# A change to a kernel

A Trainium2 kernel in Tile for eight cores. Each change is traced through the code before it is run; then its result is given, and at the end why.

## The inputs

From the reference program:

~~~python
D_MODEL = 1024
BATCH = 1
SEQ = 256
DEPTH = 4
MEM_LEN = 256
N_MIXERS = 3
MIX_W = 3 * D_MODEL // 4
XATTN_HEADS = 4
XATTN_W = D_MODEL - MIX_W
XATTN_HD = XATTN_W // XATTN_HEADS
DA_HD = 64
DA_HEADS = MIX_W // (2 * DA_HD)
Q_BLOCK = 128
N_BUCKETS = 32
MAX_DISTANCE = 128
HG_DK = 128
HG_HEADS = MIX_W // HG_DK
HG_DV = MIX_W // HG_HEADS
HG_CHUNK = 64
CONV_W = 3
D_FF = ((8 * D_MODEL // 3 + 255) // 256) * 256
LN_EPS = 1e-5
ALPHA = (2 * DEPTH) ** 0.25
BETA = (8 * DEPTH) ** -0.25
N_ATTN = (DEPTH + 2) // 3
N_HGRN = (DEPTH + 1) // 3
N_CONV = DEPTH // 3
ATTN_IN = 3 * MIX_W + XATTN_W
HGRN_IN = 5 * MIX_W + XATTN_W
CONV_IN = 3 * MIX_W + XATTN_W
kernel_name = 'hybrid_diffattn_hgrn2_shortconv_encoder'
_drawn_inputs = setup_float32
def setup_float32(seed: int = 0) -> dict:
    key = jax.random.key(0)
    ks = jax.random.split(key, 18)
    def nrm(k, shape, scale):
        return jax.random.normal(k, shape, jnp.float32) * scale
    return {
        'x': nrm(ks[0], (BATCH, SEQ, D_MODEL), 1.0),
        'mem': nrm(ks[1], (BATCH, MEM_LEN, D_MODEL), 1.0),
        'rel_bias': nrm(ks[2], (N_BUCKETS, DA_HEADS), 0.5),
        'attn_w_in': nrm(ks[3], (N_ATTN, D_MODEL, ATTN_IN), D_MODEL ** -0.5),
        'attn_lambda': nrm(ks[4], (N_ATTN, 4, DA_HD), 0.1),
        'attn_subln': 1.0 + nrm(ks[5], (N_ATTN, 2 * DA_HD), 0.02),
        'hgrn_w_in': nrm(ks[6], (N_HGRN, D_MODEL, HGRN_IN), D_MODEL ** -0.5),
        'hgrn_lower_bound': 1.0 + nrm(ks[7], (DEPTH, 2, MIX_W), 0.1),
        'hgrn_norm': 1.0 + nrm(ks[8], (N_HGRN, MIX_W), 0.02),
        'conv_w_in': nrm(ks[9], (N_CONV, D_MODEL, CONV_IN), D_MODEL ** -0.5),
        'conv_w': nrm(ks[10], (N_CONV, CONV_W, MIX_W), CONV_W ** -0.5),
        'mem_w_kv': nrm(ks[11], (DEPTH, D_MODEL, 2 * XATTN_W), D_MODEL ** -0.5),
        'w_o': nrm(ks[12], (DEPTH, D_MODEL, D_MODEL), BETA * D_MODEL ** -0.5),
        'ln_gain': 1.0 + nrm(ks[13], (DEPTH, 2, D_MODEL), 0.02),
        'ln_bias': nrm(ks[14], (DEPTH, 2, D_MODEL), 0.02),
        'ffn_w_up': nrm(ks[15], (DEPTH, D_MODEL, 2 * D_FF), D_MODEL ** -0.5),
        'ffn_conv': nrm(ks[16], (DEPTH, CONV_W, 2 * D_FF), CONV_W ** -0.5),
        'ffn_w_down': nrm(ks[17], (DEPTH, D_FF, D_MODEL), BETA * D_FF ** -0.5),
    }
def setup_float32(seed=0):
    import zlib
    import numpy as np
    out = dict(_drawn_inputs(seed))
    spreads = {}
    factors = {'attn_subln': 8.0, 'hgrn_lower_bound': 8.0, 'hgrn_norm': 25.421}
    for name, (base, spread) in spreads.items():
        noise = np.random.default_rng([zlib.crc32(name.encode()), seed]).standard_normal(out[name].shape)
        drawn = base * np.exp(spread * noise) if base else spread * noise
        out[name] = __import__('jax').numpy.asarray(drawn.astype(out[name].dtype))
    for name, factor in factors.items():
        out[name] = (out[name] * factor).astype(out[name].dtype)
    return out
def setup_inputs():
    return {k: jnp.asarray(v).astype(jnp.bfloat16) for k, v in setup_float32(0).items()}
~~~

## The kernel

This version passes the check below. Parts that the changes do not touch are left out, as marked.

~~~python
import math
import numpy as np
import ml_dtypes
import concourse.bass as bass
from concourse import mybir
BF = mybir.dt.bfloat16
F32 = mybir.dt.float32
A = mybir.AluOpType
AF = mybir.ActivationFunctionType
X = mybir.AxisListType.X
ALL = ("core_a", "core_b", "hbm")
GROUPS = [list(range(8))]
ALPHA = 8.0 ** 0.25
EPS = 1e-5
KINDS = [0, 1, 2, 0]
LB = ml_dtypes.bfloat16
def input_shard_spec():
    return {
        "mem_w_kv": (None, None, ALL),
        "w_o": (None, None, ALL),
        "ffn_w_down": (None, None, ALL),
    }
def _onehot_rel():
    rel = np.arange(511) - 255
    n = np.abs(rel)
    nf = np.maximum(n, 1).astype(np.float32)
    large = 8 + (np.log(nf / np.float32(8)) / np.float32(math.log(16.0)) * np.float32(8)).astype(np.int32)
    large = np.minimum(large, 15)
    b = np.where(rel > 0, 16, 0) + np.where(n < 8, n, large)
    oh = np.zeros((32, 512), np.float32)
    oh[b, np.arange(511)] = 1.0
    return oh
def _segment_matrices():
    g = np.zeros((128, 2, 2, 7, 128), np.float32)
    for lvl, h in ((1, 64), (2, 32), (3, 16), (4, 8)):
        for t in range(128):
            base = t // (2 * h) * 2 * h
            m = base + h
            if t >= m:
                g[m:t + 1, 0, :, lvl, t] = 1
                g[m:t, 1, :, lvl, t] = 1
            else:
                g[t + 1:m, 0, :, lvl, t] = 1
                g[t:m, 1, :, lvl, t] = 1
    for t in range(128):
        g[t + 1:, 0, 0, 0, t] = 1
        g[:t + 1, 0, 1, 0, t] = 1
        g[t:, 1, 0, 0, t] = 1
        g[:t, 1, 1, 0, t] = 1
        b = t // 8 * 8
        if t >= b + 4:
            g[b + 4:t + 1, 0, :, 5, t] = 1
            g[b + 4:t, 1, :, 5, t] = -1
        else:
            g[t + 1:b + 4, 0, :, 5, t] = -1
            g[t:b + 4, 1, :, 5, t] = 1
    g[:, :, :, 6] = -g[:, :, :, 5]
    return g.reshape(128, 2 * 2 * 896)
def _diag_masks():
    m = np.zeros((128, 6, 32), np.float32)
    for p in range(128):
        s = p % 32
        for t in range(32):
            if s // 16 == 0 and t // 16 == 1:
                m[p, 0, t] = 1
            if s // 16 == 1 and t // 16 == 0:
                m[p, 3, t] = 1
            if s // 16 == t // 16:
                if s % 16 < 8 <= t % 16:
                    m[p, 1, t] = 1
                if t % 16 < 8 <= s % 16:
                    m[p, 4, t] = 1
            if s // 8 == t // 8:
                if s <= t:
                    m[p, 2, t] = 1
                if s >= t:
                    m[p, 5, t] = 1
    return m.reshape(128, 192)
def _core_table():
    c = np.zeros((8, 128, 4, 96), np.float32)
    for r in range(8):
        for half in range(2):
            for d in range(64):
                c[r, half * 64 + d, r // 2, d] = 1
            for e in range(32):
                c[r, half * 64 + (r % 2) * 32 + e, r // 2, 64 + e] = 1
    return c.reshape(8, 128, 384)
def kernel(tc, ins, outs):
    nc = tc.nc
    ve, se, te, gp, sy = nc.vector, nc.scalar, nc.tensor, nc.gpsimd, nc.sync
# ... lines 91 to 93 left out
    ins = {k: v[tuple(slice(None) for _ in v.shape)] for k, v in ins.items()}
    from contextlib import ExitStack
    with ExitStack() as st:
        pool = st.enter_context(tc.sbuf_pool(name="sb", bufs=1))
        pp = st.enter_context(tc.psum_pool(name="ps", bufs=1))
        dp = st.enter_context(tc.tile_pool(name="dr", bufs=1, space=bass.MemoryType.DRAM))
        cnt = [0]
        def T(shape, dt=BF, tag=None, bufs=None, name=None):
            cnt[0] += 1
            kw = {}
            if tag is not None:
                kw["tag"] = tag
                if bufs is not None:
                    kw["bufs"] = bufs
            return pool.tile(shape, dt, name=name or f"t{cnt[0]}", **kw)
        def PS(shape=(128, 512)):
            cnt[0] += 1
            return pp.tile(list(shape), F32, name=f"p{cnt[0]}", tag="b", bufs=6)
        def PT():
            cnt[0] += 1
            return pp.tile([128, 1024], BF, name=f"q{cnt[0]}", tag="bt", bufs=2)
        def const(arr, name, dt=BF):
            t = nc.inline_tensor(arr.astype(LB) if dt == BF else arr.astype(np.float32), name=name)
            s = T(list(arr.shape), dt, name="c_" + name)
            gp.dma_start(out=s[:], in_=t[:])
            return s
        xmin = T([128, 2, 2, 1024], tag="big", bufs=2)
        xin, memin = xmin[:, 0], xmin[:, 1]
        sy.dma_start(out=xin, in_=ins["x"][0].rearrange("(b p) c -> p b c", p=128))
        eye = np.eye(128, dtype=np.float32)
        ident = const(eye, "ident")
        win = [None] * 4
        wo = [None] * 4
        wox = [None] * 4
        wup = [None] * 4
        wdn = [None] * 4
# ... lines 130 to 140 left out
        def load_wo(l):
            wo[l] = T([128, 6, 128], tag="wo", bufs=2)
            sy.dma_start(out=wo[l][:], in_=ins["w_o"][l, 0:768, :].rearrange("(r p) c -> p r c", p=128))
            wox[l] = T([128, 2, 128], tag="wox", bufs=2)
            for r in range(8):
                sy.dma_start(out=wox[l][r * 16:(r + 1) * 16],
                             in_=ins["w_o"][l, 768 + r * 32:768 + (r + 1) * 32, :].rearrange("(a p) c -> p a c", p=16))
        def load_ffn(l):
            wup[l] = T([128, 8, 704], tag="wup", bufs=2)
            for j in range(2):
                sy.dma_start(out=wup[l][:, :, j * 352:(j + 1) * 352],
                             in_=ins["ffn_w_up"][l, :, bass.ds(pid * 352 + j * 2816, 352)].rearrange("(k p) c -> p k c", p=128))
            wdn[l] = T([128, 8, 3, 128], tag="wdn", bufs=2)
            src = ins["ffn_w_down"][l].rearrange("(r q) c -> q r c", r=8)
            sy.dma_start(out=wdn[l][:, :, 0:2, :], in_=src[0:256].rearrange("(p i) r c -> p r i c", i=2))
            sy.dma_start(out=wdn[l][0:96, :, 2, :], in_=src[256:352])
        load_win(0)
        sy.dma_start(out=memin, in_=ins["mem"][0].rearrange("(b p) c -> p b c", p=128))
        wkv = T([128, 4, 8, 64], tag="oall", bufs=2)
        sy.dma_start(out=wkv[:], in_=ins["mem_w_kv"].rearrange("l (p k) c -> p l k c", k=8))
        rows = T([32, 128])
        ve.memset(rows[:], 0.0)
        gp_pid = gp.partition_id()
        gp_hd = gp_pid % 6
        gp.dma_start(out=rows[0:8], in_=ins["ln_gain"].rearrange("l j c -> (l j) c")[:, bass.ds(gp_pid * 128, 128)])
        gp.dma_start(out=rows[8:16], in_=ins["ln_bias"].rearrange("l j c -> (l j) c")[:, bass.ds(gp_pid * 128, 128)])
        gp.dma_start(out=rows[16:24], in_=ins["hgrn_lower_bound"].rearrange("l j c -> (l j) c")[:, bass.ds(gp_hd * 128, 128)])
        gp.dma_start(out=rows[24:25], in_=ins["hgrn_norm"][:, bass.ds(gp_hd * 128, 128)])
        gp.dma_start(out=rows[25:27], in_=ins["attn_subln"])
        gp.dma_start(out=rows[27:30], in_=ins["conv_w"][0][:, bass.ds(gp_hd * 128, 128)])
        lnrows = T([16, 1024])
        gp.dma_start(out=lnrows[0:8], in_=ins["ln_gain"].rearrange("l j c -> (l j) c"))
        gp.dma_start(out=lnrows[8:16], in_=ins["ln_bias"].rearrange("l j c -> (l j) c"))
        cvrows = T([24, 352])
        for j in range(2):
            gp.dma_start(out=cvrows[j * 12:(j + 1) * 12],
                         in_=ins["ffn_conv"].rearrange("l t c -> (l t) c")[:, bass.ds(gp_pid * 352 + j * 2816, 352)])
        relcol = T([32, 1])
        gp.dma_start(out=relcol[:], in_=ins["rel_bias"][:, bass.ds(gp_hd, 1)], allow_slow_non_contiguous=True)
        lamrow = T([128, 2, 4, 64])
        gp.dma_start(out=lamrow[:], in_=ins["attn_lambda"].rearrange("n a d -> (n a d)").partition_broadcast(128))
        oneh = const(_onehot_rel(), "onehot")
        anti = const(eye[::-1].copy(), "anti")
        coretab = nc.inline_tensor(_core_table().astype(LB), name="coretab")
        csel = T([128, 4, 96])
        gp.dma_start(out=csel[:], in_=coretab[bass.ds(gp_pid, 1)].rearrange("a p c -> p (a c)"))
        dmask = const(_diag_masks(), "dmask")
        identf = const(eye, "identf", F32)
        gmat = const(_segment_matrices(), "gmat")
        load_wo(0)
        load_ffn(0)
        ones_d = T([128, 128])
        ve.memset(ones_d[:], 1.0 / 1024)
        ones_e = T([128, 128])
        ve.memset(ones_e[:], 1.0 / 128)
        one11 = T([1, 1], F32)
        ve.memset(one11[:], 1.0)
        eps1 = T([128, 2], F32)
        ve.memset(eps1[:, 0:1], EPS)
        ve.memset(eps1[:, 1:2], EPS * 128)
        zeros = T([128, 256])
        ve.memset(zeros[:], 0.0)
        msr = T([33, 256])
# ... lines 204 to 209 left out
        xT = T([128, 8, 256], tag="z", bufs=2)
        memT = T([128, 8, 256], tag="zsq", bufs=1)
        def transpose_in(dst, src, major):
            for b in range(2):
                pt = PT()
                for k in range(8):
                    s = src[:, b, k::8] if major else src[:, b, k * 128:(k + 1) * 128]
                    te.transpose(pt[:, k * 128:(k + 1) * 128], s, ident[:])
                (ve.tensor_copy if b == 0 else se.copy)(dst[:, :, b * 128:(b + 1) * 128],
                                                        pt[:].rearrange("p (k s) -> p k s", k=8))
        transpose_in(xT, xin, False)
        prm = T([128, 32], F32)
        pt = PT()
        te.transpose(pt[:, 0:32], rows[:], ident[0:32, 0:32])
        ve.tensor_copy(prm[:], pt[:, 0:32])
        lnT = T([128, 8, 16], F32)
        pt = PT()
# ... lines 227 to 230 left out
        pt = PT()
# ... lines 232 to 252 left out
        bvd = dp.tile([1, 512], BF, name="bvd")
        gp.dma_start(out=bvd[:], in_=bv[:])
        biasT = T([128, 2, 256])
# ... lines 256 to 272 left out
        xown = T([128, 2, 128])
        sy.dma_start(out=xown[:], in_=ins["x"][0][:, bass.ds(pid * 128, 128)].rearrange("(b p) c -> p b c", p=128))
        res = T([128, 256], F32, tag="res", bufs=2)
        pt = PT()
        for b in range(2):
            te.transpose(pt[:, b * 128:(b + 1) * 128], xown[:, b, :], ident[:])
        ve.tensor_scalar(res[:], pt[:, 0:256], ALPHA, None, A.mult)
        def allgather(dst, src, pattern="R p f -> S p R f", **kw):
            with tc.collective(replica_groups=GROUPS, shared_outs=[dst], sems=1) as cc:
                (recv,) = cc.sems
                inc = cc.remote_dma_broadcast_einops(dst, src, remote_sem=recv, repeat=pattern, **kw)
                cc.wait_inc(recv, inc, acquire=[dst])
        def prep_weights(w, C, l, j):
            corr = T([33, C], tag=f"corr{C}", bufs=2)
            for c0 in range(0, C, 512):
                c1 = min(C, c0 + 512)
                p = PS()
                for k in range(8):
                    te.matmul(p[0:33, 0:c1 - c0], lhsT=gb[l, j][:, k, :], rhs=w[:, k, c0:c1], start=(k == 0), stop=(k == 7))
                se.copy(corr[:, c0:c1], p[0:33, 0:c1 - c0])
            for k in range(8):
                ve.tensor_scalar(w[:, k, :], w[:, k, :], lnT[:, k, 2 * l + j:2 * l + j + 1], None, A.mult)
            return corr
        def stats(z):
            zsq = T([128, 8, 256], tag="zsq", bufs=1)
            se.activation(zsq[:, 0:3], z[:, 0:3], AF.Square)
            ve.tensor_tensor(zsq[:, 3:8], z[:, 3:8], z[:, 3:8], A.mult)
            p = PS()
            for k in range(8):
                te.matmul(p[:, 0:256], lhsT=ones_d[:], rhs=z[:, k], start=(k == 0), stop=(k == 7))
            for k in range(8):
                te.matmul(p[:, 256:512], lhsT=ones_d[:], rhs=zsq[:, k], start=(k == 0), stop=(k == 7))
            mean = T([128, 256], F32, tag="mean", bufs=2)
            se.copy(mean[:], p[:, 0:256])
            ve.tensor_copy(msr[0:1], p[0:1, 0:256])
            msq = T([128, 256], F32, tag="msq", bufs=1)
            se.activation(msq[:], p[:, 0:256], AF.Square)
            var = T([128, 256], F32, tag="var", bufs=1)
            ve.tensor_tensor(var[:], p[:, 256:512], msq[:], A.subtract)
            ve.tensor_scalar(var[:], var[:], 0.0, None, A.max)
            lnv = T([128, 256], F32, tag="lnv", bufs=1)
            se.activation(lnv[:], var[:], AF.Ln, bias=eps1[:, 0:1])
            se.activation(msr[32:33], lnv[32:33], AF.Exp, scale=0.5)
            rstd = T([128, 256], F32, tag="rstd", bufs=2)
            se.activation(rstd[:], lnv[:], AF.Exp, scale=-0.5)
            return mean, rstd
        def rstd_cols(rstd):
            p = PS()
            for b in range(2):
                te.matmul(p[:, b:b + 1], lhsT=rstd[0:1, b * 128:(b + 1) * 128], rhs=one11[:], start=True, stop=True)
            rc = T([128, 2], F32, tag="rc", bufs=2)
            ve.tensor_copy(rc[:], p[:, 0:2])
            return rc
        def residual(zown, mean, rstd, idx):
            t = T([128, 256], F32, tag="rt", bufs=2)
            ve.tensor_tensor(t[:], zown[:], mean[:], A.subtract)
            ve.tensor_tensor(t[:], t[:], rstd[:], A.mult)
            r = T([128, 256], F32, tag="res", bufs=2)
            ve.tensor_scalar(r[:], t[:], ag_own[:, idx:idx + 1], ag_own[:, 8 + idx:9 + idx], A.mult, A.add)
            return r
        def proj_t(dst, w, c0, c1, z, corr):
            n = 8 if corr is None else 9
            for k in range(8):
                te.matmul(dst, lhsT=w[:, k, c0:c1], rhs=z[:, k], start=(k == 0), stop=(k == n - 1))
            if corr is not None:
                te.matmul(dst, lhsT=corr[:, c0:c1], rhs=msr[:], start=False, stop=True)
# ... lines 339 to 344 left out
        def scaled(dst, src, rstd, s=1.0):
# ... lines 346 to 351 left out
        def transpose_w(w_tiles, dst):
            pt = PT()
            for b in range(2):
                for k in range(2):
                    te.transpose(pt[:, k * 256 + b * 128:k * 256 + (b + 1) * 128], w_tiles[b][:, k * 128:(k + 1) * 128], ident[:])
            ve.tensor_copy(dst[:, 0], pt[:, 0:256])
            se.copy(dst[:, 1], pt[:, 256:512])
        def rms_rstd(oT, e):
# ... lines 360 to 393 left out
        def xattn(l, c0, z, rstd, corr, dst):
# ... lines 395 to 404 left out
            sm = T([128, 2], F32, tag="xsm", bufs=1)
            pr = T([128, 2, 256], tag="xpr", bufs=1)
            for b in range(2):
                se.activation(pr[:, b], s[:, b * 256:(b + 1) * 256], AF.Exp, bias=nm[:, b:b + 1], accum_out=sm[:, b:b + 1])
            rs = T([128, 2], F32, tag="xrs", bufs=1)
            ve.reciprocal(rs[:], sm[:])
            for b in range(2):
# ... lines 412 to 416 left out
                te.matmul(o[0:32, 0:256], lhsT=vx[:, l, m, :], rhs=wt[:, m], start=(m == 0), stop=(m == 1))
            xo = T([32, 256], tag="xo", bufs=2)
            se.copy(xo[:], o[0:32, 0:256])
            allgather(dst, xo[:], "R (a p) f -> S (R p) a f", sizes={"a": 2, "p": 16})
        def diff_attn(l, z, rstd, rc, corr):
            n = l // 3
            w = win[l]
# ... lines 424 to 441 left out
            for m in range(2):
                s = PS()
                for b in range(2):
                    te.matmul(s[:, b * 256:(b + 1) * 256], lhsT=anti[:], rhs=biasT[:, b], start=True, stop=False)
                    te.matmul(s[:, b * 256:(b + 1) * 256], lhsT=qT[m * 64:(m + 1) * 64, b * 128:(b + 1) * 128],
                              rhs=kT[m * 64:(m + 1) * 64], start=False, stop=True)
                nm = T([128, 2], F32, tag="nm", bufs=2)
# ... lines 449 to 471 left out
        def short_conv(l, z, rstd, corr):
            w = win[l]
            ps2 = PS()
            proj_t(ps2[:, 0:256], w, 128, 256, z, corr)
            proj_t(ps2[:, 256:512], w, 256, 384, z, corr)
            gbp = PS()
            proj_t(gbp[:, 0:256], w, 0, 128, z, corr)
            gc = T([128, 256], F32, tag="cgc", bufs=1)
            ve.tensor_tensor(gc[:], ps2[:, 0:256], rstd[:], A.mult)
            hh = T([128, 256], F32, tag="chh", bufs=1)
            ve.tensor_tensor(hh[:], ps2[:, 256:512], rstd[:], A.mult)
            ve.tensor_tensor(cpad[:, 1:257], gc[:], hh[:], A.mult)
            gbt = T([128, 256], F32, tag="cgb", bufs=1)
            ve.tensor_tensor(gbt[:], gbp[:, 0:256], rstd[:], A.mult)
            t = T([128, 256], F32, tag="ct", bufs=1)
            ve.tensor_scalar(t[:], cpad[:, 0:256], prm[:, 27:28], None, A.mult)
            ve.scalar_tensor_tensor(t[:], cpad[:, 1:257], prm[:, 28:29], t[:], A.mult, A.add)
            ve.scalar_tensor_tensor(t[:], cpad[:, 2:258], prm[:, 29:30], t[:], A.mult, A.add)
            om = T([128, 256], tag="om", bufs=2)
            ve.tensor_tensor(om[:], t[:], gbt[:], A.mult)
            return om
# ... lines 493 to 514 left out
        def hgrn(l, z, rstd, rc, corr):
# ... lines 516 to 527 left out
            rch = T([128, 2], F32, tag="rch", bufs=1)
            ve.tensor_scalar(rch[:], rc[:], 0.5, None, A.mult)
            th = T([128, 2, 256], F32, tag="hth", bufs=1)
            for b in range(2):
                se.activation(th[:, b], fz[b][:, 0:256], AF.Tanh, scale=rch[:, b:b + 1])
            qr = T([128, 256], F32, tag="hq", bufs=1)
            ve.tensor_tensor(qr[:], qg[:, 0:256], rstd[:], A.mult)
            gr = T([128, 256], F32, tag="hg", bufs=1)
            ve.tensor_tensor(gr[:], qg[:, 256:512], rstd[:], A.mult)
            qs = T([128, 256], tag="hqs", bufs=1)
            se.activation(qs[:], qr[:], AF.Silu)
            gs = T([128, 256], F32, tag="hgs", bufs=1)
            se.activation(gs[:], gr[:], AF.Silu)
            vd = T([128, 2, 128], tag="v", bufs=1)
            for b in range(2):
                se.mul(vd[:, b], ip[:, b * 128:(b + 1) * 128], rc[:, b:b + 1])
# ... lines 544 to 552 left out
                ve.tensor_tensor(kk[:, b], lb1, sg[:, b], A.subtract)
            ve.tensor_scalar(f[:], f[:], 4.6e-5, None, A.max)
            lf = T([128, 2, 256], tag="hlf", bufs=1)
            se.activation(lf[:], f[:], AF.Ln)
            pt = PT()
            for d in range(2):
                for b in range(2):
                    te.transpose(pt[:, d * 256 + b * 128:d * 256 + (b + 1) * 128], kk[:, b, d * 128:(d + 1) * 128], ident[:])
            kT = T([128, 2, 256], tag="hkT", bufs=1)
            ve.tensor_copy(kT[:].rearrange("p d t -> p (d t)"), pt[:, 0:512])
            E = T([128, 2, 2, 7, 128], tag="hE", bufs=1)
            for d in range(2):
                for b in range(2):
                    for c0, c1 in ((0, 512), (512, 896)):
                        p = PS()
                        g0 = (d * 2 + b) * 896
                        te.matmul(p[:, 0:c1 - c0], lhsT=lf[:, b, d * 128:(d + 1) * 128], rhs=gmat[:, g0 + c0:g0 + c1], start=True, stop=True)
                        se.activation(E[:, d, b].rearrange("p l t -> p (l t)")[:, c0:c1], p[:, 0:c1 - c0], AF.Exp)
            M = E
            for d in range(2):
                hi, lo = (qs[:], kT[:, d]) if d == 0 else (kT[:, d], qs[:])
# ... lines 574 to 578 left out
                            def v3(a):
                                return a.rearrange("p (n u h) -> p u n h", u=2, h=h)[:, half]
# ... lines 581 to 606 left out
                                      start=True, stop=True, tile_position=(0, j * 32))
            dm = T([128, 2, 6, 32], F32, tag="hdm", bufs=1)
            for b in range(2):
                ve.tensor_tensor(dm[:, b], dgv[:, b], dmask[:].rearrange("p (l t) -> p l t", l=6), A.mult)
            ds_ = T([128, 2, 32], F32, tag="hds", bufs=1)
            ve.reduce_sum(ds_[:], dm[:].rearrange("p b l t -> p b t l"), axis=X)
            aT = T([128, 2, 256], tag="wT", bufs=1)
# ... lines 614 to 624 left out
            om = T([128, 256], tag="om", bufs=2)
            ve.tensor_tensor(om[:], t[:], gs[:], A.mult)
            return om
        z = xT
        mean = rstd = rc = corr = None
        for l in range(4):
            kind = KINDS[l]
            nb = 5 if kind == 1 else 3
            if l > 0:
                corr = prep_weights(win[l], nb * 128 + 64, l - 1, 1)
            corr_u = prep_weights(wup[l], 704, l, 0)
            dg = T([128, 3, 2, 3, 128], tag="diag", bufs=1)
            for i in range(3):
                pc = 96 if i == 2 else 128
                for j in range(2):
                    for t in range(3):
                        c = j * 12 + l * 3 + t
                        ve.tensor_scalar(dg[0:pc, i, j, t], ident[0:pc], cvT[0:pc, i, c:c + 1], None, A.mult)
            if l > 0:
                mean, rstd = stats(z)
                rc = rstd_cols(rstd)
                res = residual(zown, mean, rstd, 2 * (l - 1) + 1)
            xall = T([128, 2, 256], tag="xall", bufs=2)
            oall = T([128, 8, 256], tag="oall", bufs=2)
            xattn(l, nb * 128, z, rstd, corr, xall[:])
            if kind == 0:
                om = diff_attn(l, z, rstd, rc, corr)
            elif kind == 1:
                om = hgrn(l, z, rstd, rc, corr)
            else:
                om = short_conv(l, z, rstd, corr)
            allgather(oall[:], om[:])
            if l < 3:
                load_win(l + 1)
                load_wo(l + 1)
                load_ffn(l + 1)
            p = PS()
            for a in range(2):
                te.matmul(p[:, 0:256], lhsT=wox[l][:, a], rhs=xall[:, a], start=(a == 0), stop=False)
            for r in range(6):
                te.matmul(p[:, 0:256], lhsT=wo[l][:, r], rhs=oall[:, r], start=False, stop=(r == 5))
            zb = T([128, 256], tag="zb", bufs=2)
            ve.tensor_tensor(zb[:], p[:, 0:256], res[:], A.add)
            zown = T([128, 256], F32, tag="zown", bufs=2)
            ve.tensor_tensor(zown[:], p[:, 0:256], res[:], A.add)
            z2 = T([128, 8, 256], tag="z", bufs=2)
            allgather(z2[:], zb[:])
            mean, rstd = stats(z2)
            res = residual(zown, mean, rstd, 2 * l)
            up = upad[0]
            gall = T([128, 3, 8, 256], tag="big", bufs=2)
            for i in range(3):
                pc = 96 if i == 2 else 128
                pu = PS()
                pv = PS()
# ... lines 680 to 687 left out
                        te.matmul(pv[0:pc, j * 256:(j + 1) * 256], lhsT=dg[0:pc, i, j, t, 0:pc], rhs=up[0:pc, i * 2 + j, t:t + 256],
                                  start=(t == 0), stop=(t == 2))
                sa = T([128, 256], F32, tag="sa", bufs=2)
                se.activation(sa[0:pc], pv[0:pc, 0:256], AF.Silu)
                gt = T([128, 256], tag="gt", bufs=3)
                ve.tensor_tensor(gt[0:pc], sa[0:pc], pv[0:pc, 256:512], A.mult)
                allgather(gall[0:pc, i], gt[0:pc])
            if l < 3:
                p = PS()
                for i in range(3):
                    pc = 96 if i == 2 else 128
                    for r in range(8):
                        te.matmul(p[:, 0:256], lhsT=wdn[l][0:pc, r, i], rhs=gall[0:pc, i, r], start=(i == 0 and r == 0), stop=(i == 2 and r == 7))
                zb = T([128, 256], tag="zb", bufs=2)
                ve.tensor_tensor(zb[:], p[:, 0:256], res[:], A.add)
                zown = T([128, 256], F32, tag="zown", bufs=2)
                ve.tensor_tensor(zown[:], p[:, 0:256], res[:], A.add)
                z = T([128, 8, 256], tag="z", bufs=2)
                allgather(z[:], zb[:])
        gfin = T([128, 2, 1024], tag="oall", bufs=2)
        gp.dma_start(out=gfin[:, 0], in_=ins["ln_gain"][3, 1].partition_broadcast(128))
        gp.dma_start(out=gfin[:, 1], in_=ins["ln_bias"][3, 1].partition_broadcast(128))
# ... lines 710 to 726 left out
        for b in range(2):
# ... lines 728 to 730 left out
            mv = T([128, 2], F32, tag="mv", bufs=2)
            ve.bn_aggr(mv[:], st6[:])
            ln = T([128, 1], F32, tag="fl", bufs=2)
            se.activation(ln[:], mv[:, 1:2], AF.Ln, bias=eps1[:, 0:1])
            rf = T([128, 1], F32, tag="fr", bufs=2)
            se.activation(rf[:], ln[:], AF.Exp, scale=-0.5)
            o1 = T([128, 8, 128], F32, tag="hE", bufs=1)
# ... lines 738 to 743 left out
~~~

## The check

Each version is built for the chip and then run in the instruction-level simulator with its race detector on. The run must end, and the outputs must be finite and agree with the reference within bounds. A version can fail by a data race, a semaphore race, a deadlock, NaN or inf, wrong values, a read of memory that it has not written, or a refusal by the build. The simulator fills memory that was never written with NaN and refuses most reads of bytes that still belong to an earlier tile. Tile gives a tile its slot at its first write; tiles of one tag take their slots in the order in which the code first writes them, while other ready work may be reordered; a deadlock over slots is found when the kernel is built.

## Change 1, to the kernel above

~~~diff
--- before.py
+++ after.py
@@ -14,6 +14,7 @@
 EPS = 1e-5
 KINDS = [0, 1, 2, 0]
 LB = ml_dtypes.bfloat16
+LNEXP = "natural_log_exp_and_others"
 def input_shard_spec():
     return {
         "mem_w_kv": (None, None, ALL),
@@ -55,7 +56,7 @@
             g[t + 1:b + 4, 0, :, 5, t] = -1
             g[t:b + 4, 1, :, 5, t] = 1
     g[:, :, :, 6] = -g[:, :, :, 5]
-    return g.reshape(128, 2 * 2 * 896)
+    return np.concatenate([np.concatenate([g[:, d, 0, 0], g[:, d, 1, 0], g[:, d, 0, 1:].reshape(128, 768)], 1) for d in range(2)], 1)
 def _diag_masks():
     m = np.zeros((128, 6, 32), np.float32)
     for p in range(128):
@@ -76,6 +77,11 @@
                 if s >= t:
                     m[p, 5, t] = 1
     return m.reshape(128, 192)
+def _pick():
+    a = np.zeros((16, 2, 128), np.float32)
+    a[0::2, 0] = 1
+    a[1::2, 1] = 1
+    return a
 def _core_table():
     c = np.zeros((8, 128, 4, 96), np.float32)
     for r in range(8):
@@ -117,11 +123,20 @@
             s = T(list(arr.shape), dt, name="c_" + name)
             gp.dma_start(out=s[:], in_=t[:])
             return s
+        sep = se.partition_id()
+        sep_hd = sep % 6
+        se.preload_act_table_set(LNEXP)
         xmin = T([128, 2, 2, 1024], tag="big", bufs=2)
         xin, memin = xmin[:, 0], xmin[:, 1]
         sy.dma_start(out=xin, in_=ins["x"][0].rearrange("(b p) c -> p b c", p=128))
         eye = np.eye(128, dtype=np.float32)
-        ident = const(eye, "ident")
+        cpk = const(np.concatenate([eye, eye[::-1], _diag_masks()], 1), "cpk")
+        ident, anti, dmask = cpk[:, 0:128], cpk[:, 128:256], cpk[:, 256:448]
+        relcol = T([32, 1])
+        gp_pid = gp.partition_id()
+        gp_hd = gp_pid % 6
+        gp.dma_start(out=relcol[:], in_=ins["rel_bias"][:, bass.ds(gp_hd, 1)], allow_slow_non_contiguous=True)
+        oneh = const(_onehot_rel(), "onehot")
         win = [None] * 4
         wo = [None] * 4
         wox = [None] * 4
@@ -142,15 +157,14 @@
             wo[l] = T([128, 6, 128], tag="wo", bufs=2)
             sy.dma_start(out=wo[l][:], in_=ins["w_o"][l, 0:768, :].rearrange("(r p) c -> p r c", p=128))
             wox[l] = T([128, 2, 128], tag="wox", bufs=2)
-            for r in range(8):
-                sy.dma_start(out=wox[l][r * 16:(r + 1) * 16],
-                             in_=ins["w_o"][l, 768 + r * 32:768 + (r + 1) * 32, :].rearrange("(a p) c -> p a c", p=16))
-        def load_ffn(l):
+            sy.dma_start(out=wox[l][:], in_=ins["w_o"][l, 768:1024, :].rearrange("(p a) c -> p a c", a=2))
+        def load_up(l):
             wup[l] = T([128, 8, 704], tag="wup", bufs=2)
             for j in range(2):
                 sy.dma_start(out=wup[l][:, :, j * 352:(j + 1) * 352],
                              in_=ins["ffn_w_up"][l, :, bass.ds(pid * 352 + j * 2816, 352)].rearrange("(k p) c -> p k c", p=128))
-            wdn[l] = T([128, 8, 3, 128], tag="wdn", bufs=2)
+        def load_dn(l):
+            wdn[l] = T([128, 8, 3, 128], tag="wdn", bufs=1)
             src = ins["ffn_w_down"][l].rearrange("(r q) c -> q r c", r=8)
             sy.dma_start(out=wdn[l][:, :, 0:2, :], in_=src[0:256].rearrange("(p i) r c -> p r i c", i=2))
             sy.dma_start(out=wdn[l][0:96, :, 2, :], in_=src[256:352])
@@ -160,37 +174,38 @@
         sy.dma_start(out=wkv[:], in_=ins["mem_w_kv"].rearrange("l (p k) c -> p l k c", k=8))
         rows = T([32, 128])
         ve.memset(rows[:], 0.0)
-        gp_pid = gp.partition_id()
-        gp_hd = gp_pid % 6
-        gp.dma_start(out=rows[0:8], in_=ins["ln_gain"].rearrange("l j c -> (l j) c")[:, bass.ds(gp_pid * 128, 128)])
-        gp.dma_start(out=rows[8:16], in_=ins["ln_bias"].rearrange("l j c -> (l j) c")[:, bass.ds(gp_pid * 128, 128)])
-        gp.dma_start(out=rows[16:24], in_=ins["hgrn_lower_bound"].rearrange("l j c -> (l j) c")[:, bass.ds(gp_hd * 128, 128)])
-        gp.dma_start(out=rows[24:25], in_=ins["hgrn_norm"][:, bass.ds(gp_hd * 128, 128)])
-        gp.dma_start(out=rows[25:27], in_=ins["attn_subln"])
-        gp.dma_start(out=rows[27:30], in_=ins["conv_w"][0][:, bass.ds(gp_hd * 128, 128)])
+        se.dma_start(out=rows[0:8], in_=ins["ln_gain"].rearrange("l j c -> (l j) c")[:, bass.ds(sep * 128, 128)])
+        se.dma_start(out=rows[8:16], in_=ins["ln_bias"].rearrange("l j c -> (l j) c")[:, bass.ds(sep * 128, 128)])
+        se.dma_start(out=rows[16:24], in_=ins["hgrn_lower_bound"].rearrange("l j c -> (l j) c")[:, bass.ds(sep_hd * 128, 128)])
+        se.dma_start(out=rows[24:25], in_=ins["hgrn_norm"][:, bass.ds(sep_hd * 128, 128)])
+        se.dma_start(out=rows[25:27], in_=ins["attn_subln"])
+        se.dma_start(out=rows[27:30], in_=ins["conv_w"][0][:, bass.ds(sep_hd * 128, 128)])
+        lamrow = T([128, 2, 4, 64])
+        se.dma_start(out=lamrow[:], in_=ins["attn_lambda"].rearrange("n a d -> (n a d)").partition_broadcast(128))
         lnrows = T([16, 1024])
-        gp.dma_start(out=lnrows[0:8], in_=ins["ln_gain"].rearrange("l j c -> (l j) c"))
-        gp.dma_start(out=lnrows[8:16], in_=ins["ln_bias"].rearrange("l j c -> (l j) c"))
+        se.dma_start(out=lnrows[0:8], in_=ins["ln_gain"].rearrange("l j c -> (l j) c"))
+        se.dma_start(out=lnrows[8:16], in_=ins["ln_bias"].rearrange("l j c -> (l j) c"))
         cvrows = T([24, 352])
         for j in range(2):
-            gp.dma_start(out=cvrows[j * 12:(j + 1) * 12],
-                         in_=ins["ffn_conv"].rearrange("l t c -> (l t) c")[:, bass.ds(gp_pid * 352 + j * 2816, 352)])
-        relcol = T([32, 1])
-        gp.dma_start(out=relcol[:], in_=ins["rel_bias"][:, bass.ds(gp_hd, 1)], allow_slow_non_contiguous=True)
-        lamrow = T([128, 2, 4, 64])
-        gp.dma_start(out=lamrow[:], in_=ins["attn_lambda"].rearrange("n a d -> (n a d)").partition_broadcast(128))
-        oneh = const(_onehot_rel(), "onehot")
-        anti = const(eye[::-1].copy(), "anti")
+            se.dma_start(out=cvrows[j * 12:(j + 1) * 12],
+                         in_=ins["ffn_conv"].rearrange("l t c -> (l t) c")[:, bass.ds(sep * 352 + j * 2816, 352)])
         coretab = nc.inline_tensor(_core_table().astype(LB), name="coretab")
         csel = T([128, 4, 96])
-        gp.dma_start(out=csel[:], in_=coretab[bass.ds(gp_pid, 1)].rearrange("a p c -> p (a c)"))
-        dmask = const(_diag_masks(), "dmask")
-        identf = const(eye, "identf", F32)
-        gmat = const(_segment_matrices(), "gmat")
+        se.dma_start(out=csel[:], in_=coretab[bass.ds(sep, 1)].rearrange("a p c -> p (a c)"))
         load_wo(0)
-        load_ffn(0)
-        ones_d = T([128, 128])
-        ve.memset(ones_d[:], 1.0 / 1024)
+        load_up(0)
+        load_dn(0)
+        gmat = T([128, 2048])
+        gmat_d = nc.inline_tensor(_segment_matrices().astype(LB), name="gmat")
+        identf = T([128, 128], F32)
+        ve.tensor_copy(identf[:], ident)
+        onesel = T([128, 3], F32)
+        ve.memset(onesel[:], 0.0)
+        ve.memset(onesel[:, 1:2], 1.0 / 1024)
+        oneb = T([128, 3])
+        ve.tensor_copy(oneb[:], onesel[:])
+        pick = T([16, 2, 128], F32)
+        gp.dma_start(out=pick[:], in_=nc.inline_tensor(_pick(), name="pick")[:])
         ones_e = T([128, 128])
         ve.memset(ones_e[:], 1.0 / 128)
         one11 = T([1, 1], F32)
@@ -214,7 +229,7 @@
                 pt = PT()
                 for k in range(8):
                     s = src[:, b, k::8] if major else src[:, b, k * 128:(k + 1) * 128]
-                    te.transpose(pt[:, k * 128:(k + 1) * 128], s, ident[:])
+                    te.transpose(pt[:, k * 128:(k + 1) * 128], s, ident)
                 (ve.tensor_copy if b == 0 else se.copy)(dst[:, :, b * 128:(b + 1) * 128],
                                                         pt[:].rearrange("p (k s) -> p k s", k=8))
         transpose_in(xT, xin, False)
@@ -275,8 +290,10 @@
         res = T([128, 256], F32, tag="res", bufs=2)
         pt = PT()
         for b in range(2):
-            te.transpose(pt[:, b * 128:(b + 1) * 128], xown[:, b, :], ident[:])
+            te.transpose(pt[:, b * 128:(b + 1) * 128], xown[:, b, :], ident)
         ve.tensor_scalar(res[:], pt[:, 0:256], ALPHA, None, A.mult)
+        resg = T([128, 256], F32, tag="resg", bufs=2)
+        ve.tensor_scalar(resg[:], res[:], prm[:, 0:1], None, A.mult)
         def allgather(dst, src, pattern="R p f -> S p R f", **kw):
             with tc.collective(replica_groups=GROUPS, shared_outs=[dst], sems=1) as cc:
                 (recv,) = cc.sems
@@ -290,32 +307,54 @@
                 for k in range(8):
                     te.matmul(p[0:33, 0:c1 - c0], lhsT=gb[l, j][:, k, :], rhs=w[:, k, c0:c1], start=(k == 0), stop=(k == 7))
                 se.copy(corr[:, c0:c1], p[0:33, 0:c1 - c0])
-            for k in range(8):
-                ve.tensor_scalar(w[:, k, :], w[:, k, :], lnT[:, k, 2 * l + j:2 * l + j + 1], None, A.mult)
             return corr
-        def stats(z):
-            zsq = T([128, 8, 256], tag="zsq", bufs=1)
-            se.activation(zsq[:, 0:3], z[:, 0:3], AF.Square)
-            ve.tensor_tensor(zsq[:, 3:8], z[:, 3:8], z[:, 3:8], A.mult)
+        def send_z(p, res, resg, idx):
+            zb = T([128, 256], tag="zb", bufs=2)
+            ve.scalar_tensor_tensor(zb[:], p, prm[:, idx:idx + 1], resg[:], A.mult, A.add)
+            z = T([128, 8, 256], tag="z", bufs=2)
+            allgather(z[:], zb[:])
+            zown = T([128, 256], F32, tag="zown", bufs=2)
+            ve.tensor_tensor(zown[:], p, res[:], A.add)
+            zs = T([128, 2, 256], tag="zs", bufs=2)
+            se.activation(zs[:, 1], zown[:], AF.Square)
+            ve.tensor_copy(zs[:, 0], zown[:])
+            q = PS()
+            te.matmul(q[0:2, 0:256], lhsT=oneb[:, 1:3], rhs=zs[:, 0], start=True, stop=False)
+            te.matmul(q[0:2, 0:256], lhsT=oneb[:, 0:2], rhs=zs[:, 1], start=False, stop=True)
+            part = T([2, 256], F32, tag="part", bufs=2)
+            se.copy(part[:], q[0:2, 0:256])
+            tot = T([16, 256], F32, tag="tot", bufs=2)
+            allgather(tot[:], part[:], "R p f -> S (R p) f")
+            return z, zown, tot
+        def stats(tot):
             p = PS()
-            for k in range(8):
-                te.matmul(p[:, 0:256], lhsT=ones_d[:], rhs=z[:, k], start=(k == 0), stop=(k == 7))
-            for k in range(8):
-                te.matmul(p[:, 256:512], lhsT=ones_d[:], rhs=zsq[:, k], start=(k == 0), stop=(k == 7))
-            mean = T([128, 256], F32, tag="mean", bufs=2)
-            se.copy(mean[:], p[:, 0:256])
-            ve.tensor_copy(msr[0:1], p[0:1, 0:256])
+            for j in range(2):
+                te.matmul(p[:, j * 256:(j + 1) * 256], lhsT=pick[:, j], rhs=tot[:], start=True, stop=True)
             msq = T([128, 256], F32, tag="msq", bufs=1)
             se.activation(msq[:], p[:, 0:256], AF.Square)
             var = T([128, 256], F32, tag="var", bufs=1)
             ve.tensor_tensor(var[:], p[:, 256:512], msq[:], A.subtract)
             ve.tensor_scalar(var[:], var[:], 0.0, None, A.max)
             lnv = T([128, 256], F32, tag="lnv", bufs=1)
-            se.activation(lnv[:], var[:], AF.Ln, bias=eps1[:, 0:1])
-            se.activation(msr[32:33], lnv[32:33], AF.Exp, scale=0.5)
+            order(se.activation(lnv[:], var[:], AF.Ln, bias=eps1[:, 0:1]), preload[0])
             rstd = T([128, 256], F32, tag="rstd", bufs=2)
             se.activation(rstd[:], lnv[:], AF.Exp, scale=-0.5)
+            ve.tensor_copy(msr[0:1], p[0:1, 0:256])
+            se.activation(msr[32:33], lnv[32:33], AF.Exp, scale=0.5)
+            mean = T([128, 256], F32, tag="mean", bufs=2)
+            se.copy(mean[:], p[:, 0:256])
             return mean, rstd
+        preload = [None]
+        def order(ins_, after):
+            if after is not None:
+                tc.add_manual_dep(ins_.ins, after.ins.name,
+                                  mybir.DependencyInfo(mybir.DependencyClass.NoSync, mybir.DependencyReason.DATA), reason="table set")
+            return ins_
+        def reload_tables(*after):
+            pl = se.preload_act_table_set(LNEXP)
+            for a in after:
+                order(pl, a)
+            preload[0] = pl
         def rstd_cols(rstd):
             p = PS()
             for b in range(2):
@@ -329,7 +368,10 @@
             ve.tensor_tensor(t[:], t[:], rstd[:], A.mult)
             r = T([128, 256], F32, tag="res", bufs=2)
             ve.tensor_scalar(r[:], t[:], ag_own[:, idx:idx + 1], ag_own[:, 8 + idx:9 + idx], A.mult, A.add)
-            return r
+            rg = T([128, 256], F32, tag="resg", bufs=2)
+            if idx < 7:
+                ve.tensor_scalar(rg[:], r[:], prm[:, idx + 1:idx + 2], None, A.mult)
+            return r, rg
         def proj_t(dst, w, c0, c1, z, corr):
             n = 8 if corr is None else 9
             for k in range(8):
@@ -353,7 +395,7 @@
             pt = PT()
             for b in range(2):
                 for k in range(2):
-                    te.transpose(pt[:, k * 256 + b * 128:k * 256 + (b + 1) * 128], w_tiles[b][:, k * 128:(k + 1) * 128], ident[:])
+                    te.transpose(pt[:, k * 256 + b * 128:k * 256 + (b + 1) * 128], w_tiles[b][:, k * 128:(k + 1) * 128], ident)
             ve.tensor_copy(dst[:, 0], pt[:, 0:256])
             se.copy(dst[:, 1], pt[:, 256:512])
         def rms_rstd(oT, e):
@@ -405,7 +447,7 @@
             sm = T([128, 2], F32, tag="xsm", bufs=1)
             pr = T([128, 2, 256], tag="xpr", bufs=1)
             for b in range(2):
-                se.activation(pr[:, b], s[:, b * 256:(b + 1) * 256], AF.Exp, bias=nm[:, b:b + 1], accum_out=sm[:, b:b + 1])
+                order(se.activation(pr[:, b], s[:, b * 256:(b + 1) * 256], AF.Exp, bias=nm[:, b:b + 1], accum_out=sm[:, b:b + 1]), preload[0])
             rs = T([128, 2], F32, tag="xrs", bufs=1)
             ve.reciprocal(rs[:], sm[:])
             for b in range(2):
@@ -417,7 +459,7 @@
                 te.matmul(o[0:32, 0:256], lhsT=vx[:, l, m, :], rhs=wt[:, m], start=(m == 0), stop=(m == 1))
             xo = T([32, 256], tag="xo", bufs=2)
             se.copy(xo[:], o[0:32, 0:256])
-            allgather(dst, xo[:], "R (a p) f -> S (R p) a f", sizes={"a": 2, "p": 16})
+            allgather(dst, xo[:], "R (p a) f -> S (R p) a f", sizes={"a": 2, "p": 16})
         def diff_attn(l, z, rstd, rc, corr):
             n = l // 3
             w = win[l]
@@ -442,7 +484,7 @@
             for m in range(2):
                 s = PS()
                 for b in range(2):
-                    te.matmul(s[:, b * 256:(b + 1) * 256], lhsT=anti[:], rhs=biasT[:, b], start=True, stop=False)
+                    te.matmul(s[:, b * 256:(b + 1) * 256], lhsT=anti, rhs=biasT[:, b], start=True, stop=False)
                     te.matmul(s[:, b * 256:(b + 1) * 256], lhsT=qT[m * 64:(m + 1) * 64, b * 128:(b + 1) * 128],
                               rhs=kT[m * 64:(m + 1) * 64], start=False, stop=True)
                 nm = T([128, 2], F32, tag="nm", bufs=2)
@@ -528,16 +570,18 @@
             rch = T([128, 2], F32, tag="rch", bufs=1)
             ve.tensor_scalar(rch[:], rc[:], 0.5, None, A.mult)
             th = T([128, 2, 256], F32, tag="hth", bufs=1)
-            for b in range(2):
-                se.activation(th[:, b], fz[b][:, 0:256], AF.Tanh, scale=rch[:, b:b + 1])
+            acts = []
+            for b in range(2):
+                acts.append(se.activation(th[:, b], fz[b][:, 0:256], AF.Tanh, scale=rch[:, b:b + 1]))
             qr = T([128, 256], F32, tag="hq", bufs=1)
             ve.tensor_tensor(qr[:], qg[:, 0:256], rstd[:], A.mult)
             gr = T([128, 256], F32, tag="hg", bufs=1)
             ve.tensor_tensor(gr[:], qg[:, 256:512], rstd[:], A.mult)
             qs = T([128, 256], tag="hqs", bufs=1)
-            se.activation(qs[:], qr[:], AF.Silu)
+            acts.append(se.activation(qs[:], qr[:], AF.Silu))
             gs = T([128, 256], F32, tag="hgs", bufs=1)
-            se.activation(gs[:], gr[:], AF.Silu)
+            acts.append(se.activation(gs[:], gr[:], AF.Silu))
+            reload_tables(*acts)
             vd = T([128, 2, 128], tag="v", bufs=1)
             for b in range(2):
                 se.mul(vd[:, b], ip[:, b * 128:(b + 1) * 128], rc[:, b:b + 1])
@@ -553,21 +597,26 @@
                 ve.tensor_tensor(kk[:, b], lb1, sg[:, b], A.subtract)
             ve.tensor_scalar(f[:], f[:], 4.6e-5, None, A.max)
             lf = T([128, 2, 256], tag="hlf", bufs=1)
-            se.activation(lf[:], f[:], AF.Ln)
+            order(se.activation(lf[:], f[:], AF.Ln), preload[0])
             pt = PT()
             for d in range(2):
                 for b in range(2):
-                    te.transpose(pt[:, d * 256 + b * 128:d * 256 + (b + 1) * 128], kk[:, b, d * 128:(d + 1) * 128], ident[:])
+                    te.transpose(pt[:, d * 256 + b * 128:d * 256 + (b + 1) * 128], kk[:, b, d * 128:(d + 1) * 128], ident)
             kT = T([128, 2, 256], tag="hkT", bufs=1)
             ve.tensor_copy(kT[:].rearrange("p d t -> p (d t)"), pt[:, 0:512])
             E = T([128, 2, 2, 7, 128], tag="hE", bufs=1)
             for d in range(2):
                 for b in range(2):
-                    for c0, c1 in ((0, 512), (512, 896)):
-                        p = PS()
-                        g0 = (d * 2 + b) * 896
-                        te.matmul(p[:, 0:c1 - c0], lhsT=lf[:, b, d * 128:(d + 1) * 128], rhs=gmat[:, g0 + c0:g0 + c1], start=True, stop=True)
-                        se.activation(E[:, d, b].rearrange("p l t -> p (l t)")[:, c0:c1], p[:, 0:c1 - c0], AF.Exp)
+                    lft = lf[:, b, d * 128:(d + 1) * 128]
+                    g0 = d * 1024
+                    p = PS()
+                    te.matmul(p[:, 0:128], lhsT=lft, rhs=gmat[:, g0 + b * 128:g0 + (b + 1) * 128], start=True, stop=True)
+                    te.matmul(p[:, 128:512], lhsT=lft, rhs=gmat[:, g0 + 256:g0 + 640], start=True, stop=True)
+                    ef = E[:, d, b].rearrange("p l t -> p (l t)")
+                    se.activation(ef[:, 0:512], p[:], AF.Exp)
+                    p = PS()
+                    te.matmul(p[:, 0:384], lhsT=lft, rhs=gmat[:, g0 + 640:g0 + 1024], start=True, stop=True)
+                    se.activation(ef[:, 512:896], p[:, 0:384], AF.Exp)
             M = E
             for d in range(2):
                 hi, lo = (qs[:], kT[:, d]) if d == 0 else (kT[:, d], qs[:])
@@ -607,7 +656,7 @@
                                       start=True, stop=True, tile_position=(0, j * 32))
             dm = T([128, 2, 6, 32], F32, tag="hdm", bufs=1)
             for b in range(2):
-                ve.tensor_tensor(dm[:, b], dgv[:, b], dmask[:].rearrange("p (l t) -> p l t", l=6), A.mult)
+                ve.tensor_tensor(dm[:, b], dgv[:, b], dmask.rearrange("p (l t) -> p l t", l=6), A.mult)
             ds_ = T([128, 2, 32], F32, tag="hds", bufs=1)
             ve.reduce_sum(ds_[:], dm[:].rearrange("p b l t -> p b t l"), axis=X)
             aT = T([128, 2, 256], tag="wT", bufs=1)
@@ -625,14 +674,7 @@
             om = T([128, 256], tag="om", bufs=2)
             ve.tensor_tensor(om[:], t[:], gs[:], A.mult)
             return om
-        z = xT
-        mean = rstd = rc = corr = None
-        for l in range(4):
-            kind = KINDS[l]
-            nb = 5 if kind == 1 else 3
-            if l > 0:
-                corr = prep_weights(win[l], nb * 128 + 64, l - 1, 1)
-            corr_u = prep_weights(wup[l], 704, l, 0)
+        def mk_diag(l):
             dg = T([128, 3, 2, 3, 128], tag="diag", bufs=1)
             for i in range(3):
                 pc = 96 if i == 2 else 128
@@ -640,39 +682,48 @@
                     for t in range(3):
                         c = j * 12 + l * 3 + t
                         ve.tensor_scalar(dg[0:pc, i, j, t], ident[0:pc], cvT[0:pc, i, c:c + 1], None, A.mult)
+            return dg
+        z = xT
+        mean = rstd = rc = corr = None
+        corr_u = prep_weights(wup[0], 704, 0, 0)
+        for l in range(4):
+            kind = KINDS[l]
+            nb = 5 if kind == 1 else 3
             if l > 0:
-                mean, rstd = stats(z)
+                mean, rstd = stats(tot)
                 rc = rstd_cols(rstd)
-                res = residual(zown, mean, rstd, 2 * (l - 1) + 1)
             xall = T([128, 2, 256], tag="xall", bufs=2)
             oall = T([128, 8, 256], tag="oall", bufs=2)
-            xattn(l, nb * 128, z, rstd, corr, xall[:])
-            if kind == 0:
-                om = diff_attn(l, z, rstd, rc, corr)
-            elif kind == 1:
+            if kind == 1:
                 om = hgrn(l, z, rstd, rc, corr)
+                allgather(oall[:], om[:])
+                xattn(l, nb * 128, z, rstd, corr, xall[:])
             else:
-                om = short_conv(l, z, rstd, corr)
-            allgather(oall[:], om[:])
+                xattn(l, nb * 128, z, rstd, corr, xall[:])
+                om = diff_attn(l, z, rstd, rc, corr) if kind == 0 else short_conv(l, z, rstd, corr)
+                allgather(oall[:], om[:])
+            if l > 0:
+                res, resg = residual(zown, mean, rstd, 2 * (l - 1) + 1)
+                load_dn(l)
+            if l == 0:
+                sy.dma_start(out=gmat[:], in_=gmat_d[:])
             if l < 3:
                 load_win(l + 1)
                 load_wo(l + 1)
-                load_ffn(l + 1)
+            dg = mk_diag(l)
             p = PS()
             for a in range(2):
                 te.matmul(p[:, 0:256], lhsT=wox[l][:, a], rhs=xall[:, a], start=(a == 0), stop=False)
             for r in range(6):
                 te.matmul(p[:, 0:256], lhsT=wo[l][:, r], rhs=oall[:, r], start=False, stop=(r == 5))
-            zb = T([128, 256], tag="zb", bufs=2)
-            ve.tensor_tensor(zb[:], p[:, 0:256], res[:], A.add)
-            zown = T([128, 256], F32, tag="zown", bufs=2)
-            ve.tensor_tensor(zown[:], p[:, 0:256], res[:], A.add)
-            z2 = T([128, 8, 256], tag="z", bufs=2)
-            allgather(z2[:], zb[:])
-            mean, rstd = stats(z2)
-            res = residual(zown, mean, rstd, 2 * l)
+            z2, zown, tot = send_z(p[:, 0:256], res, resg, 2 * l)
+            if l < 3:
+                corr = prep_weights(win[l + 1], (5 if KINDS[l + 1] == 1 else 3) * 128 + 64, l, 1)
+                load_up(l + 1)
+            mean, rstd = stats(tot)
             up = upad[0]
             gall = T([128, 3, 8, 256], tag="big", bufs=2)
+            silus = []
             for i in range(3):
                 pc = 96 if i == 2 else 128
                 pu = PS()
@@ -688,22 +739,20 @@
                         te.matmul(pv[0:pc, j * 256:(j + 1) * 256], lhsT=dg[0:pc, i, j, t, 0:pc], rhs=up[0:pc, i * 2 + j, t:t + 256],
                                   start=(t == 0), stop=(t == 2))
                 sa = T([128, 256], F32, tag="sa", bufs=2)
-                se.activation(sa[0:pc], pv[0:pc, 0:256], AF.Silu)
+                silus.append(se.activation(sa[0:pc], pv[0:pc, 0:256], AF.Silu))
                 gt = T([128, 256], tag="gt", bufs=3)
                 ve.tensor_tensor(gt[0:pc], sa[0:pc], pv[0:pc, 256:512], A.mult)
                 allgather(gall[0:pc, i], gt[0:pc])
+            reload_tables(*silus)
+            res, resg = residual(zown, mean, rstd, 2 * l)
             if l < 3:
                 p = PS()
                 for i in range(3):
                     pc = 96 if i == 2 else 128
                     for r in range(8):
                         te.matmul(p[:, 0:256], lhsT=wdn[l][0:pc, r, i], rhs=gall[0:pc, i, r], start=(i == 0 and r == 0), stop=(i == 2 and r == 7))
-                zb = T([128, 256], tag="zb", bufs=2)
-                ve.tensor_tensor(zb[:], p[:, 0:256], res[:], A.add)
-                zown = T([128, 256], F32, tag="zown", bufs=2)
-                ve.tensor_tensor(zown[:], p[:, 0:256], res[:], A.add)
-                z = T([128, 8, 256], tag="z", bufs=2)
-                allgather(z[:], zb[:])
+                z, zown, tot = send_z(p[:, 0:256], res, resg, 2 * l + 1)
+                corr_u = prep_weights(wup[l + 1], 704, l + 1, 0)
         gfin = T([128, 2, 1024], tag="oall", bufs=2)
         gp.dma_start(out=gfin[:, 0], in_=ins["ln_gain"][3, 1].partition_broadcast(128))
         gp.dma_start(out=gfin[:, 1], in_=ins["ln_bias"][3, 1].partition_broadcast(128))
@@ -731,7 +780,7 @@
             mv = T([128, 2], F32, tag="mv", bufs=2)
             ve.bn_aggr(mv[:], st6[:])
             ln = T([128, 1], F32, tag="fl", bufs=2)
-            se.activation(ln[:], mv[:, 1:2], AF.Ln, bias=eps1[:, 0:1])
+            order(se.activation(ln[:], mv[:, 1:2], AF.Ln, bias=eps1[:, 0:1]), preload[0])
             rf = T([128, 1], F32, tag="fr", bufs=2)
             se.activation(rf[:], ln[:], AF.Exp, scale=-0.5)
             o1 = T([128, 8, 128], F32, tag="hE", bufs=1)
~~~

### Trace

1. The diff by hunk:
   - `LNEXP`; `_segment_matrices` now returns 128 x 2048; `_pick` gives a (16, 2, 128) array.
   - `sep`, `sep_hd` and a table preload; `cpk` packs ident, anti and dmask; `relcol` and `oneh` move earlier.
   - `wox` loads in (p a) order; `load_ffn` splits into `load_up` and `load_dn`, with wdn at bufs=1.
   - Parameter DMAs move from gp to se; gmat loads late; `onesel`, `oneb` and `pick` are new; `ones_d` goes.
   - `resg` is new; `prep_weights` loses its gain scaling; `send_z` adds tags zs, part and tot; `stats` takes tot; `order` and `reload_tables` are new.
   - The xattn gather pattern changes, the hgrn E loop is rewritten, and the main loop is reordered.

2. Gain folding: does each sent z carry the gain that its consumer expects? Before, `w` was multiplied by gain column 2l+j. Now `zb = p * prm[:, idx] + resg`. `prm[:, 0:8]` is the transpose of `rows[0:8]`, this core's ln_gain rows. The first send has idx 0, with `resg = res * prm[:, 0:1]`. `residual(..., 2l)` makes `rg` with column 2l+1, and the following send uses 2l+1. `residual(..., 2(l-1)+1)` makes column 2l, and the next send uses 2l. At l=3 the values are 5 giving column 6, send 6, then residual 6 giving column 7. The branch idx=7 is never called. The gains match on every trip.

3. `prep_weights` computed corr from raw w before the scaling, and still does. `msr` rows 0 and 32 hold mean and standard deviation of the unscaled z, as before. The arguments for win[l+1] are (l, 1), the same pair as (l-1, 1) one trip later. At l=0 the mixers read the old `corr` = None, since the assignment comes after the mixer.

4. Statistics: with `onesel` nonzero only in column 1, `oneb[:,1:3]` is [1/1024, 0] and `oneb[:,0:2]` is [0, 1/1024]. Row 0 of q gets the mean part plus 0; row 1 gets 0 plus the square part. The first matmul has start=True and covers both rows and 256 columns; the second accumulates there. `tot` row 2R+p comes from "(R p)". `_pick` sets even rows for j=0 and odd rows for j=1, so p holds the mean in columns 0:256 and E[z²] in 256:512. Both operands of that matmul are F32, K=16, N=256. The second group's start clears bits of the bank, not data, as the Trainium skill's PSUM page states; the first group is already complete.

5. `scalar_tensor_tensor` reads only `p` from PSUM, with `prm` F32 and `resg` in SBUF: legal. `zs`, `part` and `tot` are fully written before reads.

6. gmat: levels 1 to 6 are set with `:` over b, so they do not depend on b. Per d the layout is level 0 of b=0, level 0 of b=1, then 768 columns. E columns 0:128 take `g0 + b*128`; 128:512 take 256:640 (levels 1–3); 512:896 take 640:1024 (levels 4–6). For d=1, g0=1024 and the end is 2048. The two matmuls share one bank on disjoint columns, each a single group, and both precede the Exp. The DMA at l=0 precedes the read at l=1; it is bf16 to bf16 on the sync queue.

7. wox: partition p, slot a now holds row 768+2p+a. The gather sends xo row 2p+a of core R to partition 16R+p, slot a. The feature index is 32R+2p+a = 2(16R+p)+a, which agrees. Is the source split legal? The old pattern also split the 32 source partitions into two axes; the new one steps partitions by 2 for fixed a. The DMA page warns about non-leading dims that step partitions. How `remote_dma_broadcast_einops` lowers this is not printed, so this stays an open risk without a printed failure.

8. Slots. corr704 has two slots: corr_u(0), corr of win[1], then corr_u(1), which is written after FFN 0 has finished with corr_u(0). The hgrn corr stays live beside it. wdn with one slot: load_dn(1) is coded after FFN 0's down matmuls, so its wait is on earlier work. z, zown, res, resg, mean and rstd each alternate between at most two live tiles. `diag` is rewritten only after the previous layer's readers. No later read holds a slot that an earlier write needs.

9. Moved hgrn before xattn in layer 1: both om and xo gathers still complete before the wo sum. Tags of one slot between them are written in the new code order, each after its readers. The hgrn and xattn bodies are partly left out.

10. `reload_tables`: the preload depends on the Silu or Tanh activations coded earlier, and later Ln or Exp depend on the preload. Could the edges be backwards and form a cycle? `add_manual_dep(from_inst, to_inst.name)` gets the later instruction as from, with an earlier name. With that reading every edge points back in code. At layer 0 `preload[0]` is None and `order` skips. Table content stays safe, since the build places a load before every activation that needs one.

11. Parameter DMAs on se: all sources and destinations are bf16, so no cast on HWDGE; `sep` offsets use registers of the issuing engine. `pick` is F32 to F32. `rows` has its memset first, and Tile orders the DMAs after it. `prm` is transposed after them. `ident` is an AP; indexing such as `ident[0:pc]` matches how `xin` is used.

12. Space per partition: removed 3072 (gmat), 6144 (wdn), 256 (ones_d), total 9472 bytes. Added 2048 each for resg, zs, part and tot, 1024 for pick, 64 for the small ones, total 9280. cpk is 896, equal to 256+256+384. The net is 192 bytes less.

13. Reuse of `tot` across cores: it goes through the same `tc.collective` with `shared_outs=[dst]` and `acquire=[dst]` as z, so remote writes wait for the slot. Every core traces the same order of collectives. That leaves the left-out lines: a use of `load_ffn` or `ones_d` there cannot be excluded.

14. Weighing: arithmetic, slots, operands and space all close. The riskiest new access is the stride-2 partition source in the xattn gather; its indices are closed by the matching `"(p a) c -> p a c"` load, and its lowering is not printed. The direction of the manual dependency is the second risk. The forecast is a pass.

Verdict before the run: it passes the check (chance of passing: 77 in 100).

### Result

The version passed the check.

## Why change 1 passed

A near version was refused by the build:

~~~text
ValueError: Not enough space for pool "sb" with 217.15625 kb per partition, max_allocated=0 in MemoryType.SB. There was 207.8740234375 kb per partition left
Pool allocated at kernel.py:119
~~~

From that version to this one:

~~~diff
--- before.py
+++ after.py
@@ -165,5 +165,5 @@
                              in_=ins["ffn_w_up"][l, :, bass.ds(pid * 352 + j * 2816, 352)].rearrange("(k p) c -> p k c", p=128))
         def load_dn(l):
-            wdn[l] = T([128, 8, 3, 128], tag="wdn", bufs=2)
+            wdn[l] = T([128, 8, 3, 128], tag="wdn", bufs=1)
             src = ins["ffn_w_down"][l].rearrange("(r q) c -> q r c", r=8)
             sy.dma_start(out=wdn[l][:, :, 0:2, :], in_=src[0:256].rearrange("(p i) r c -> p r i c", i=2))
@@ -676,5 +676,5 @@
             return om
         def mk_diag(l):
-            dg = T([128, 3, 2, 3, 128], tag="diag", bufs=2)
+            dg = T([128, 3, 2, 3, 128], tag="diag", bufs=1)
             for i in range(3):
                 pc = 96 if i == 2 else 128
~~~

The tightest place is the SBUF budget. The code keeps it with `wdn[l] = T([128, 8, 3, 128], tag="wdn", bufs=1)` and `dg = T([128, 3, 2, 3, 128], tag="diag", bufs=1)`.

The near version gave both tags `bufs=2`. A wdn slot takes 8 x 3 x 128 x 2 = 6144 bytes per partition. A diag slot takes 3 x 2 x 3 x 128 x 2 = 4608 bytes. Together that is 10.5 KiB. The refused pool wanted 217.15625 KiB where 207.8740234375 was left. Without 10.5 KiB it wants 206.65625 KiB and fits with 1247 bytes to spare. Either second slot alone would exceed the limit. The rule comes from the message: the pool's total must fit the space left per partition.

One slot must also not deadlock. `load_dn(l)` is called for l > 0 after the mixer, so it is coded after the previous layer's matmuls on `wdn[l][0:pc, r, i]`. `dg = mk_diag(l)` likewise follows the previous layer's reads of `dg`. Each new first write therefore waits only for earlier-coded readers. In the kernel before the change `load_ffn(l + 1)` sat before layer l's down matmuls and wdn had `bufs=2`. Moving the one-slot load back there was not run.

The trace in hindsight. The forecast was right. Steps 8 and 12 decided it: the first closes the one-slot tags, the second finds the change 192 bytes smaller per partition than a kernel that fitted.



Step 12 compares versions and never forms the pool total, which is 206.65625 KiB by the message. Steps 7, 9, 10 and 13 rested partly on unprinted lines or a guess: the lowering of the stride-2 gather source, the hgrn and xattn bodies, the direction of `add_manual_dep`, and the claim that remote writes wait for the slot. The result settles that the build and simulator accept the gather and the edges, and that no left-out line uses the removed `load_ffn` or `ones_d`. Behaviour on a chip stays not run.

To carry over. When a change adds tiles and alters `bufs`, recount bytes per partition slot by slot; where a tag drops to one slot, check that each new first write is coded after the last reader of the previous tile.
